# A change to a kernel

A Trainium2 kernel in raw Bass. Each change is traced through the code before it is run; then its result is given, and at the end why.

## The inputs

From the reference program:

~~~python
D_MODEL = 1024
BATCH = 1
SEQ = 512
DEPTH = 1
DEC_BATCH = 8
DEC_SEQ = 4
PAST_LEN = 2048
PAGE_SIZE = 128
HEAD_DIM = 64
N_Q_HEADS = 16
N_KV_HEADS = 2
GQA_GROUP = N_Q_HEADS // N_KV_HEADS
WINDOW = 128
ROPE_THETA = 10000.0
POOL_WIDTH = D_MODEL
POOL_WINDOWS = (2, 4, 8, 16)
N_POOL_GROUPS = len(POOL_WINDOWS)
POOL_GROUP_WIDTH = POOL_WIDTH // N_POOL_GROUPS
POOL_STATE_LEN = max(POOL_WINDOWS) - 1
N_EXPERT_GROUPS = 4
EXPERTS_PER_GROUP = 8
N_EXPERTS = N_EXPERT_GROUPS * EXPERTS_PER_GROUP
TOP_K_INNER = 2
D_EXPERT = 512
MOE_BLOCK = 128
RMS_EPS = 1e-6
Q_W = N_Q_HEADS * HEAD_DIM
KV_W = N_KV_HEADS * HEAD_DIM
OFF_K = Q_W
OFF_V = OFF_K + KV_W
OFF_U = OFF_V + KV_W
OFF_GA = OFF_U + POOL_WIDTH
OFF_GP = OFF_GA + D_MODEL
IN_W = OFF_GP + D_MODEL
kernel_name = 'hybrid_swa_sink_pool_hmoe_step'
_drawn_inputs = setup_inputs
def setup_inputs(seed: int = 0) -> dict:
    key = jax.random.key(seed)
    ks = jax.random.split(key, 24)
    L = DEPTH
    C = POOL_GROUP_WIDTH
    nrm = lambda k, shape, scale: jax.random.normal(k, shape, jnp.float32) * scale
    return {
        'x_prompt': nrm(ks[0], (BATCH, SEQ, D_MODEL), 1.0),
        'x_sample': nrm(ks[1], (DEC_BATCH, DEC_SEQ, D_MODEL), 1.0),
        'cache_k': nrm(ks[2], (L, DEC_BATCH, WINDOW, N_KV_HEADS, HEAD_DIM), 1.0),
        'cache_v': nrm(ks[3], (L, DEC_BATCH, WINDOW, N_KV_HEADS, HEAD_DIM), 1.0),
        'state_pool': nrm(ks[4], (L, DEC_BATCH, POOL_STATE_LEN, POOL_WIDTH), 1.0),
        'norm_mix_g': 1.0 + nrm(ks[5], (L, D_MODEL), 0.05),
        'w_in': nrm(ks[6], (L, D_MODEL, IN_W), D_MODEL ** -0.5),
        'q_norm_g': 1.0 + nrm(ks[7], (L, HEAD_DIM), 0.05),
        'k_norm_g': 1.0 + nrm(ks[8], (L, HEAD_DIM), 0.05),
        'attn_sinks': nrm(ks[9], (L, N_Q_HEADS), 1.0),
        'w_attn_branch': nrm(ks[10], (L, Q_W, D_MODEL), Q_W ** -0.5),
        'pool_mix_w': nrm(ks[11], (L, N_POOL_GROUPS, C, C), C ** -0.5),
        'pool_scale': 1.0 + nrm(ks[12], (L, POOL_WIDTH), 0.1),
        'w_pool_branch': nrm(ks[13], (L, POOL_WIDTH, D_MODEL), POOL_WIDTH ** -0.5),
        'w_out': nrm(ks[14], (L, D_MODEL, D_MODEL), D_MODEL ** -0.5),
        'norm_ffn_g': 1.0 + nrm(ks[15], (L, D_MODEL), 0.05),
        'w_route_group': nrm(ks[16], (L, D_MODEL, N_EXPERT_GROUPS), D_MODEL ** -0.5),
        'b_route_group': nrm(ks[17], (L, N_EXPERT_GROUPS), 0.01),
        'w_route_expert': nrm(ks[18], (L, D_MODEL, N_EXPERTS), D_MODEL ** -0.5),
        'b_route_expert': nrm(ks[19], (L, N_EXPERTS), 0.01),
        'w_expert_gate': nrm(ks[20], (L, N_EXPERTS, D_MODEL, D_EXPERT), D_MODEL ** -0.5),
        'w_expert_up': nrm(ks[21], (L, N_EXPERTS, D_MODEL, D_EXPERT), D_MODEL ** -0.5),
        'w_expert_down': nrm(ks[22], (L, N_EXPERTS, D_EXPERT, D_MODEL), D_EXPERT ** -0.5),
    }
def setup_inputs(seed=0):
    import zlib
    import numpy as np
    out = dict(_drawn_inputs(seed))
    spreads = {}
    factors = {'q_norm_g': 3.873, 'attn_sinks': 4.606, 'b_route_group': 6.363, 'b_route_expert': 5.149}
    for name, (base, spread) in spreads.items():
        noise = np.random.default_rng([zlib.crc32(name.encode()), seed]).standard_normal(out[name].shape)
        drawn = base * np.exp(spread * noise) if base else spread * noise
        out[name] = __import__('jax').numpy.asarray(drawn.astype(out[name].dtype))
    for name, factor in factors.items():
        out[name] = (out[name] * factor).astype(out[name].dtype)
    return out
~~~

## The kernel

This version passes the check below. Parts that the changes do not touch are left out, as marked.

~~~python
from contextlib import ExitStack
import numpy as np
import concourse.bass as bass
from concourse import mybir
ALU = mybir.AluOpType
ACT = mybir.ActivationFunctionType
AX_X = mybir.AxisListType.X
F32 = mybir.dt.float32
BF16 = mybir.dt.bfloat16
U32 = mybir.dt.uint32
I32 = mybir.dt.int32
P = 128
D = 1024
KD = D // P
SEQ = 512
DEC_B, DEC_S = 8, 4
DEC = DEC_B * DEC_S
T = SEQ + DEC
NT = 5
ROWS = [P, P, P, P, DEC]
HALF = T // 2
PAST_LEN = 2048
HD = 64
NKV, NI = 2, 8
# ... lines 25 to 30 left out
NG, EG = 4, 8
NE = NG * EG
DE = 512
JX, JH = D // P, DE // P
C = 64
# ... lines 36 to 42 left out
ORDER = [4, 0, 1, 2, 3]
# ... lines 44 to 46 left out
CONST = {}
# ... lines 48 to 51 left out
    CONST[_name] = (_at, _n)
    _at += _n
NCONST = _at
# ... lines 55 to 95 left out
def build(nc, a, o):
    with ExitStack() as ctx:
        def sb(name, shape, dt=F32):
            return ctx.enter_context(nc.sbuf_tensor(name, shape, dt))
        def sem(name):
            return ctx.enter_context(nc.semaphore(name))
        const = sb("const", [P, NCONST])
        cbf = sb("cbf", [P, 2 * P], BF16)
        g_mix = sb("g_mix", [P, KD])
        g_ffn = sb("g_ffn", [P, 2, KD])
# ... lines 106 to 113 left out
        stat = sb("stat", [P, 3, NT])
# ... lines 115 to 118 left out
        arena = sb("arena", [P, ARENA])
        def split(v, shape):
            if len(shape) == 1:
                return v
            names = "abcd"[:len(shape)]
            return v.rearrange(f"p ({' '.join(names)}) -> p {' '.join(names)}", **dict(zip(names, shape)))
        def area(at, *shape):
            n = int(np.prod(shape))
            assert at + n <= ARENA
            return split(arena[:, at:at + n], shape)
# ... lines 129 to 152 left out
        u_decT = area(47616, KD, DEC)
        x_cols = [area(19584 + t * D, KD, ROWS[t]) for t in range(NT)]
        x_first = [area(27200 + t * D, D) for t in range(NT)]
        rot = area(11968, 4, NT, HD)
        g_qk = area(13248, 2, HD)
        x_sq = area(13376, D)
# ... lines 159 to 164 left out
        kcT = area(7616, DEC_B, P + DEC)
        vc_rows = area(8896, DEC_B, P)
        probs = [area(at, 2048) for at in (11968, 23936)]
        probsT = [area(at, 512) for at in (14016, 14528, 25984, 26496)]
# ... lines 169 to 175 stand in the diff
        w_route = area(14592, KD, NG + NE)
        SCRATCH, SCRATCH_END = 14880, 15232
        x2T = [area(49280 + 512 * c, 4, P) for c in range(2)]
        dec_x2T = area(49280, KD, DEC)
        CHUNK_AT = [19584 + 4096 * c for c in range(7)] + [0, 4096, 15232]
        EARLY = 7
        x_rows = [area(8192 + s * D, D) for s in range(2)]
        y_rows = [area(10240 + s * D, D) for s in range(2)]
        xT = [area(13568 + s * 512, JX, C) for s in range(2)]
# ... lines 185 to 187 left out
        LIST, LIST_END = 50304, 50688
        part_logits = area(LIST, NT - 1, NG + NE)
        OV = 11264
        one_hot_bf = sb("one_hot_bf", [P, NT, NE], BF16)
# ... lines 192 to 197 left out
        list_i = sb("list_i", [C, NE], U32)
# ... lines 199 to 203 left out
        ps = ctx.enter_context(nc.psum_tensor("ps", [P, 8, 512], F32))
        def cc(name, *shape):
            at, n = CONST[name]
            return split(const[:, at:at + n], shape or (n,))
        ident = cc("ident")
        before_bf, ones_bf = (cbf[:, n * P:(n + 1) * P] for n in range(2))
# ... lines 210 to 275 left out
        out_ready = sem("out_ready")
        x2_ready = sem("x2_ready")
# ... lines 278 to 281 left out
        turned = sem("turned")
# ... lines 283 to 288 left out
        hn_ready = sem("hn_ready")
        logit_ready = sem("logit_ready")
        gexp_ready = sem("gexp_ready")
        choice_ready = sem("choice_ready")
        count_ready = sem("count_ready")
        hit_ready = sem("hit_ready")
        list_ready = sem("list_ready")
# ... lines 296 to 301 stand in the diff
        item_own = sem("item_own")
        xe_ready = sem("xe_ready")
        xe_taken = sem("xe_taken")
# ... lines 305 to 316 left out
        y_start = [sem(f"y_start{t}") for t in range(NT)]
# ... lines 318 to 345 left out
        def blocks(n):
            at = entry_words(entry(n))
# ... lines 348 to 372 left out
        at = [SCRATCH]
        def take(*shape):
            n = int(np.prod(shape))
            at[0] += n
            assert at[0] <= SCRATCH_END
            return area(at[0] - n, *shape)
        logits = take(NG + NE)
        g_tmp, g_pen = take(NG), take(NG)
        allowed, e_tmp = take(NG, EG), take(NG, EG)
        wide = take(2, NE)
# ... lines 383 to 389 stand in the diff
            return half_no(j, 1)
# ... lines 391 to 397 stand in the diff
            return 3 * NE - 1 if e == NE - 1 else 3 * e + 4
        chunk_of = {}
        for e in range(NE):
            chunk_of[up_no(e, 0)], chunk_of[up_no(e, 1)], chunk_of[down_no(e)] = (0, e), (1, e), (2, e)
        def w_up(n):
            return area(CHUNK_AT[n % N_CHUNK], JX // 2, 2, DE)
        def w_down(n):
            return area(CHUNK_AT[n % N_CHUNK], JH, D)
# ... lines 406 to 409 left out
        def _(sp):
# ... lines 411 to 418 left out
            sp.dma_start(const[:, 0:NFIRST], a["const"][:, 0:NFIRST]).then_inc(ident_in, 16)
# ... lines 420 to 427 left out
            sp.dma_start(x_first[3], a["x"][3 * P:SEQ, :]).then_inc(x_in[3], 16)
            for q in range(4):
                sp.dma_start(x_first[4][DEC * q:DEC * (q + 1), :], a["x"][SEQ:, :]).then_inc(x_in[4], 16)
            sp.dma_start(const[:, NFIRST:], a["const"][:, NFIRST:]).then_inc(const_in, 16)
# ... lines 432 to 434 left out
            sp.dma_start(r_bias[:, 0:NG], a["b_group"].partition_broadcast(P)).then_inc(const_in, 16)
            sp.dma_start(r_bias[:, NG:], a["b_expert"].partition_broadcast(P)).then_inc(const_in, 16)
# ... lines 437 to 443 left out
            sp.dma_start(uT[:, :, UP + SEQ:], a["state_T"]).then_inc(state_in, 16)
# ... lines 445 to 462 left out
            for kk in range(2):
                sp.dma_start(w_out[kk], a["w_out"][kk]).then_inc(wo_in, 16)
            sp.dma_start(w_route[:, :, 0:NG], k_major(a["w_group"])).then_inc(route_in, 16)
            sp.dma_start(w_route[:, :, NG:], k_major(a["w_expert"])).then_inc(route_in, 16)
# ... lines 467 to 473 stand in the diff
                if part < 2:
                    sp.dma_start(w_up(n), a["w_gu"][expert_at(e), part]).then_inc(chunk_in[n % N_CHUNK], 16)
                else:
                    sp.dma_start(w_down(n), a["w_ed"][expert_at(e)]).then_inc(chunk_in[n % N_CHUNK], 16)
            def start_y(j):
                t = ORDER[j]
                sp.wait_ge(x2_ready, last_half(j) + 1)
                sp.dma_start(o["y"][t * P:t * P + ROWS[t], :], x[t][0:ROWS[t], :]).then_inc(y_start[t], 16)
            sp.wait_ge(unit_merged, 8)
            for n in range(2):
                load_chunk(n)
# ... lines 485 to 504 stand in the diff
                sp.wait_ge((ga_used, gu_ready, dn_ready)[part], e + 1)
                load_chunk(n)
# ... lines 507 to 520 left out
        def _(pool):
# ... lines 522 to 537 left out
            pool.dma_start(o["ks"][:, WIN - DEC_S:, :], k_rows[0:DEC, 4, :]).then_inc(kv_out, 16)
            pool.dma_start(o["vs"][:, WIN - DEC_S:, :], v_rows[0:DEC, 4, :]).then_inc(kv_out, 16)
# ... lines 540 to 543 left out
            pool.dma_start(o["up_T"], uT[:, :, UP + SEQ - UP:UP + SEQ]).then_inc(nu_out, 16)
            pool.tensor_copy(split(u_decT.rearrange("p k n -> p (k n)"), (KD, DEC_B, DEC_S)),
                             uT[:, :, UP + SEQ:].rearrange("p k (b u) -> p k b u", b=DEC_B)[:, :, :, UP:]).then_inc(u_dec_copied, 1)
            pool.wait_ge(u_dec_copied, 1)
            pool.dma_start(o["us_T"], u_decT).then_inc(nu_out, 16)
            for j, t in enumerate(ORDER[:NT - 1]):
                pool.wait_ge(hn_ready, j + 1)
                pool.dma_start(hn_rows[t * P:t * P + ROWS[t], :], xn[j % 2][0:ROWS[t], :]).then_inc(hn_out[j % 2], 16)
            def gather_x(index, s):
                pool.indirect_dma_start(
                    out=x_rows[s][0:C, :], out_offset=None, in_=hn_rows,
                    in_offset=bass.IndirectOffsetOnAxis(ap=index, axis=0),
                    bounds_check=T - 1, oob_is_err=False).then_inc(x_full[s], 16)
            def add_y(index, s):
                pool.indirect_dma_start(
                    out=o["y"], out_offset=bass.IndirectOffsetOnAxis(ap=index, axis=0),
                    in_=y_rows[s][0:C, :], in_offset=None, compute_op=ALU.add,
                    bounds_check=T - 1, oob_is_err=False).then_inc(y_out[s], 16)
# ... lines 562 to 575 stand in the diff
                if e >= 4:
                    for q in range(2):
                        pool.wait_ge(y_taken[q], e - 3)
                    add_y(list_i[:, e - 4:e - 3], e % 2)
            pool.wait_ge(item_ready, 1)
            n_item = pool.value_load(n_item_i[0:1, 0:1], min_val=0, max_val=NOV)
            with pool.If(n_item > 0):
                pool.wait_ge(y_out[1], 16 * (NE // 2))
                with pool.Fori(0, n_item) as i:
# ... lines 585 to 588 left out
                    gather_x(item_list_i[:, :], 0)
# ... lines 590 to 594 left out
        def _(act):
# ... lines 596 to 598 left out
            def root(t):
                act.wait_ge(x_in[t], 16 if t < NT - 1 else 64)
                act.activation(x_sq, x_first[t], ACT.Square, accum_out=stat[:, 0, t:t + 1]).then_inc(ssq_ready, 1)
# ... lines 602 to 606 left out
            for n in range(3 * NT):
# ... lines 608 to 623 left out
                elif u == 0:
                    act.wait_ge(zeros_set, 4)
                    for v in range(NKV):
                        rows = slice(64 + 32 * v, 96 + 32 * v)
# ... lines 628 to 649 left out
            def take_c12(n):
                m, bank = tiles_of(n)[0], banks(n)[0]
                act.wait_ge(prod_ready, done[(n, "3")])
                if kind(n) == U:
# ... lines 654 to 656 left out
                    copy(split(uT[:, m, UP + SEQ:], (DEC_B, USEG))[:, :, UP:],
                         split(ps[:, bank, SEQ - HALF:HALF], (DEC_B, DEC_S))).then_inc(c12_act, 1)
# ... lines 659 to 690 left out
            def take_heads(i):
                act.wait_ge(o_ready, i + 1)
                if i == DECODE:
                    out = attnT[:, :, SEQ:].rearrange("p i (b s) -> p b i s", s=DEC_S)
                    copy(out, split(ps[:, 5, 0:256], (DEC_B, NI, DEC_S))).then_inc(o_taken, 1)
                    return
                b, g = group(i)[0:2]
                copy(attnT[:, 4 * g:4 * g + 4, b * P:(b + 1) * P], split(ps[:, 5, :], (4, P))).then_inc(o_taken, 1)
# ... lines 699 to 769 left out
            def square(j, c):
                t = ORDER[j]
                r, cols = ROWS[t], slice(0, D) if j == 0 else slice(c * 512, (c + 1) * 512)
                act.wait_ge(x2_ready, half_no(j, c) + 1)
# ... lines 774 to 776 left out
            def root2(j):
# ... lines 778 to 782 left out
                act.activation(stat[0:r, 1, t:t + 1], ssq[0:r, 0 if j == 0 else 1, t:t + 1], ACT.Sqrt,
                               bias=eps[0:r, :] if j == 0 else half_ms[0:r, t:t + 1], scale=1.0 / D).then_inc(root2_ready, 1)
            def take_turned(h):
                act.wait_ge(turned, h + 1)
                above(act, logit_ready, h - 1)
                if h == 0:
                    copy(dec_x2T, split(ps[:, 4, 0:KD * DEC], (KD, DEC))).then_inc(x2T_taken, 1)
                    return
                copy(x2T[(h - 1) % 2], split(ps[:, 4, :], (4, P))).then_inc(x2T_taken, 1)
            def normalised(j):
# ... lines 793 to 795 left out
                act.activation(xn[j % 2][0:r, :], x[t][0:r, :], ACT.Copy, scale=stat[0:r, 2, t:t + 1]).then_inc(hn_ready, 1)
# ... lines 797 to 803 left out
            for j in range(1, NT):
                square(j, 1)
                root2(j)
                if j < NT - 1:
                    take_turned(half_no(j, 1))
                normalised(j)
            act.wait_ge(choice_ready, NT)
            act.activation(g_exp, g_diff, ACT.Exp)
            act.activation(e_exp, e_diff, ACT.Exp).then_inc(gexp_ready, 1)
            def take_hidT(e, s):
                act.wait_ge(hidT_ready, e + 1)
                copy(hidT[s], split(ps[:, 4 + s, 0:JH * C], (JH, C))).then_inc(hidT_taken, 1)
# ... lines 816 to 823 left out
            def step(e, k, half):
                s = k % 2
                take_hidT(e - 1, 1 - s)
                do_silu(e, s)
                take_y(e - 1, 1 - s, half - (1 - s))
            for t in range(2, NT):
                act.wait_ge(y_start[t], 16)
            do_silu(0, 0)
            for k in range(1, 1 + UNROLL):
                step(k, k, k // 2)
            with act.Fori(1, STEPS) as it:
                for k in range(1, 1 + UNROLL):
                    step(it * UNROLL + k, k, it * (UNROLL // 2) + k // 2)
# ... lines 837 to 847 left out
        def _(dve):
# ... lines 849 to 853 left out
            def over(v, n):
                return v.unsqueeze(2).to_broadcast((v.shape[0], v.shape[1], n))
            def across(v, n):
                return v.unsqueeze(1).to_broadcast((v.shape[0], n, v.shape[1]))
            tt, ts, stt = dve.tensor_tensor, dve.tensor_scalar, dve.scalar_tensor_tensor
            dve.wait_ge(g_in, 16)
            def gained(t):
                r, at = ROWS[t], t * P
                dve.wait_ge(xT_in[t], 16)
                tt(hU[:, :, at:at + r], x_cols[t], over(g_mix[:], r), ALU.mult).then_inc(hT_ready, 1)
            def inverse(t):
                dve.wait_ge(root_ready, t + 1)
                dve.reciprocal(stat[:, 2, t:t + 1], stat[:, 1, t:t + 1]).then_inc(rstd_ready, 1)
# ... lines 867 to 890 left out
                dve.tensor_copy(before_bf, cc("before"))
# ... lines 892 to 896 left out
            def scale_hT(t):
                r, at = ROWS[t], t * P
                dve.wait_ge(rb_ready, 1)
                rb = ps[:, 2 + t // 4, (t % 4) * P:(t % 4) * P + r]
                tt(hT[:, :, at:at + r], hU[:, :, at:at + r], across(rb, KD), ALU.mult).then_inc(hT_scaled, 1)
# ... lines 902 to 907 left out
            def last_sums(b, at):
                dve.wait_ge(tsum_ready, at + 2)
                tt(b["t2"], b["22"], b["t1"], ALU.subtract).then_inc(tsum_ready, 1)
                dve.wait_ge(tsum_ready, at + 3)
                tt(b["t4"], b["21"], b["t2"], ALU.subtract).then_inc(tsum_ready, 1)
            def take_rotT(n):
                u, t = n // NT, tile_of[n]
                r, at = ROWS[t], t * P
# ... lines 916 to 997 left out
            def gated(n, m, h, value):
                cols = slice(h * HALF, (h + 1) * HALF)
# ... lines 1000 to 1005 left out
            def take_c22(n):
# ... lines 1007 to 1010 left out
                if kind(n) == U:
# ... lines 1012 to 1014 left out
                    tt(split(uT[:, m, UP + SEQ:], (DEC_B, USEG))[:, :, UP:], split(xx[:, SEQ - HALF:], (DEC_B, DEC_S)),
                       split(y[:, SEQ - HALF:], (DEC_B, DEC_S)), ALU.add).then_inc(c22_taken, 1)
# ... lines 1017 to 1073 left out
            def maxima(i, v):
                dve.wait_ge(s_ready, i + 1)
                if i == DECODE:
                    link(dve.memset(d_probs[:, :, 160:256], 0.0))
                    tt(d_probs[:, :, 0:160], ps[:, 0:4, 0:160], cc("dec_mask", 4, 160), ALU.add).then_inc(s_taken, 1)
# ... lines 1079 to 1081 left out
                    ts(d_stat[:, 2, :], d_stat[:, 0, :], dec_sink[:, 0:1], None, ALU.add).then_inc(nmax_ready, 1)
                    return
                s, (b, g, w, tiles) = i % 2, group(i)
                p, cols = probs[s][:, 4 * v * w:4 * (v + 1) * w], slice(4 * v, 4 * v + 4)
                tt(split(p, (2, 2, w)), ps[:, 2 * v:2 * v + 2, 0:2 * w].rearrange("p b (i k) -> p b i k", i=2),
                   cc("band")[:, 2 * P - w:].unsqueeze(1).unsqueeze(1).to_broadcast((P, 2, 2, w)), ALU.add).then_inc(s_taken, 1)
# ... lines 1088 to 1090 left out
                tt(a_stat[:, s, 2, cols], a_stat[:, s, 0, cols], neg_sink[:, g, v, :], ALU.subtract).then_inc(nmax_ready, 1)
            def normalise(i, v):
                dve.wait_ge(exp_ready, first_half[i] + v + 1)
                if i == DECODE:
# ... lines 1095 to 1097 left out
                    tt(d_probs[:, :, 0:160], d_probs[:, :, 0:160], over(d_stat[:, 1, :], 160), ALU.mult).then_inc(p_ready, 1)
                    return
                s, w, cols = i % 2, group(i)[2], slice(4 * v, 4 * v + 4)
                link(tt(a_stat[:, s, 1, cols], a_stat[:, s, 1, cols], a_stat[:, s, 3, cols], ALU.add))
                dve.reciprocal(a_stat[:, s, 1, cols], a_stat[:, s, 1, cols]).then_inc(inv_ready, 1)
# ... lines 1103 to 1113 left out
            dve.tensor_copy(kcT[:, :, P:], kT[:, SEQ:].unsqueeze(1).to_broadcast((P, DEC_B, DEC))).then_inc(own_keys, 1)
# ... lines 1115 to 1158 left out
            def add_out(j, c):
                t = ORDER[j]
                r, h = ROWS[t], half_no(j, c)
                dve.wait_ge(x_again[t], 16)
# ... lines 1163 to 1169 stand in the diff
                ins.then_inc(x2_ready, 1)
            def half_mean(j):
                t = ORDER[j]
                r = ROWS[t]
                dve.wait_ge(ssq2_ready, half_no(j, 0) + 1)
                ts(half_ms[0:r, t:t + 1], ssq[0:r, 0, t:t + 1], 1.0 / D, EPS, ALU.mult, ALU.add).then_inc(half_ms_ready, 1)
            def inverse2(j):
                t = ORDER[j]
                r = ROWS[t]
                dve.wait_ge(root2_ready, j + 1)
                dve.reciprocal(stat[0:r, 2, t:t + 1], stat[0:r, 1, t:t + 1]).then_inc(rstd2_ready, 1)
            def choice(j):
                t = ORDER[j]
                r = ROWS[t]
                lg, g_t, pen, allow, e_t = (v[0:r] for v in (logits, g_tmp, g_pen, allowed, e_tmp))
                gm, gb, m1, b1, m2, b2 = (v[0:r, :] for v in (g_max, g_best, e_max1, e_best1, e_max2, e_best2))
                gl, el = lg[:, 0:NG], split(lg[:, NG:], (NG, EG))
                g_rank, e_rank = cc("group_rank")[0:r, :], split(cc("expert_rank")[0:r, :], (NG, EG))
                hots = [pick[0:r, c, t, 1, :].rearrange("p (e g) -> p g e", g=NG) for c in range(2)]
# ... lines 1189 to 1191 left out
                if j > 0:
                    base = part_logits[0:r, t, :]
                    link(stt(base, base, stat[0:r, 2, t:t + 1], r_bias[0:r, :], ALU.mult, ALU.add))
                dve.wait_ge(logit_ready, last_half(j) + 1)
                stt(lg, ps[0:r, 6, t * 36:(t + 1) * 36], stat[0:r, 2, t:t + 1], base, ALU.mult, ALU.add)\
# ... lines 1197 to 1199 left out
                link(stt(g_t, gl, gm, g_rank, ALU.is_equal, ALU.mult))
                link(dve.tensor_reduce(gb, g_t, AX_X, ALU.max))
                link(ts(pen, g_t, gb, NEVER, ALU.not_equal, ALU.mult))
                link(tt(allow, el, over(pen, EG), ALU.add))
                link(dve.tensor_reduce(m1, flat_allow, AX_X, ALU.max))
                link(stt(e_t, allow, m1, e_rank, ALU.is_equal, ALU.mult))
                link(dve.tensor_reduce(b1, flat_e, AX_X, ALU.max))
                link(ts(hots[0], e_t, b1, None, ALU.is_equal))
                link(stt(allow, hots[0], NEVER, allow, ALU.mult, ALU.add))
                link(dve.tensor_reduce(m2, flat_allow, AX_X, ALU.max))
                link(stt(e_t, allow, m2, e_rank, ALU.is_equal, ALU.mult))
                link(dve.tensor_reduce(b2, flat_e, AX_X, ALU.max))
                link(ts(hots[1], e_t, b2, None, ALU.is_equal))
                ts(g_diff[0:r, t, :], gl, gm, None, ALU.subtract)
# ... lines 1214 to 1229 stand in the diff
            link(dve.memset(e_diff, 0.0))
            add_out(0, 0)
            inverse2(0)
# ... lines 1233 to 1239 left out
            for j in range(1, NT):
                add_out(j, 1)
                if j == 1:
                    dve.wait_ge(logit_ready, NT)
                    dve.tensor_copy(part_logits, split(ps[:, 6, 36 * NT:36 * (2 * NT - 1)], (NT - 1, NG + NE))).then_inc(first_logits, 1)
                    dve.wait_ge(first_logits, 1)
                if j == NT - 1:
                    dve.wait_ge(turned, last_half(j) + 1)
                    dve.tensor_copy(x2T[1], split(ps[:, 4, :], (4, P))).then_inc(x2T_last, 1)
                inverse2(j)
                if j > 1:
# ... lines 1251 to 1256 stand in the diff
            link(dve.tensor_reduce(g_share, g_exp, AX_X, ALU.add))
            link(dve.reciprocal(g_share, g_share))
            link(ts(w_second, e_exp, 1.0, None, ALU.add))
            link(dve.reciprocal(w_second, w_second))
            link(tt(w_first, g_share, w_second, ALU.mult))
            link(tt(w_second, w_first, e_exp, ALU.mult))
            for c, w in enumerate((w_first, w_second)):
                ins = tt(pick[:, c, :, 1, :], pick[:, c, :, 1, :], over(w, NE), ALU.mult)
            ins.then_inc(hit_ready, 1)
            dve.wait_ge(list_ready, 2)
            link(dve.tensor_copy(list_w[:], ps[0:C, 4, 0:NE]))
            dve.wait_ge(count_ready, 1)
            link(dve.tensor_copy(count[:], ps[:, 7, 256:256 + NE]))
            def exclusive_sum(out, v, cum):
                link(dve.memset(cum[0][:, 0:NE], 0.0))
                link(dve.memset(cum[1][:, 0:NE], 0.0))
                link(dve.tensor_copy(cum[0][:, NE:], v))
                n, s = 1, 0
                while n < NE:
# ... lines 1276 to 1284 stand in the diff
                    .then_inc(hid_ready, 1)
            def take_y(e, s, turn):
                dve.wait_ge(dn_ready, e + 1)
# ... lines 1288 to 1290 left out
            def column(table, e):
                return table[0:C, e:e + 1] if isinstance(e, int) else table[0:C, bass.ds(e, 1)]
            def step(e, k, half, last=False):
                s = k % 2
                hidden(e, s, column(list_w, e))
                if not last:
                    take_x(e + 1, 1 - s)
                if not isinstance(e, int) or e > 0:
                    take_y(e - 1, 1 - s, half - (1 - s))
            def list_items():
                at = [LIST]
                def take(*shape):
                    n = int(np.prod(shape))
                    at[0] += n
                    return area(at[0] - n, *shape)
                more, before, base = (take(NE) for _ in range(3))
                cums = [take(2 * NE) for _ in range(2)]
                steps, total = take(NOV), take(1)
                assert at[0] <= LIST_END
                for t in range(2, NT):
                    dve.wait_ge(y_start[t], 16)
                edges_at = CONST["cos"][0]
                edges = split(const[:, edges_at:edges_at + NE * 8], (NE, 8))
                sel, tmp = (area(OV + c * NOV * NE, NOV, NE) for c in range(2))
                link(tt(edges, over(count[:], 8), across(cc("chunk_edge"), NE), ALU.is_gt))
                link(dve.tensor_reduce(more, edges, AX_X, ALU.add))
                exclusive_sum(before, more, cums)
                link(ts(base, before, -float(C), float(C), ALU.mult, ALU.add))
                link(tt(sel, over(cc("item"), NE), across(before, NOV), ALU.is_ge))
                link(tt(before, before, more, ALU.add))
                link(tt(tmp, over(cc("item"), NE), across(before, NOV), ALU.is_lt))
                link(tt(sel, sel, tmp, ALU.mult))
                for c, v in enumerate((cc("expert_id"), base)):
                    link(tt(tmp, sel, across(v, NOV), ALU.mult))
                    link(dve.tensor_reduce(item[:, c, :], tmp, AX_X, ALU.add))
                link(ts(steps, cc("item"), float(C), None, ALU.mult))
                link(tt(item[:, 1, :], item[:, 1, :], steps, ALU.add))
# ... lines 1328 to 1334 stand in the diff
                step(k, k, k // 2)
            with dve.Fori(1, STEPS) as it:
                for k in range(1, 1 + UNROLL):
# ... lines 1338 to 1340 left out
            def list_item(i):
# ... lines 1342 to 1344 left out
                for c in range(2):
                    ts(item_rank[:, c, :], rank[:, c, :], chunk, None, ALU.subtract).then_inc(item_own, 1)
                    dve.wait_ge(item_own, i * N_ITEM + (c * 2 + 1))
                    tt(hit[:, c], across(cc("place"), NT), over(item_rank[:, c, :], C), ALU.is_equal).then_inc(item_own, 1)
                dve.wait_ge(item_own, i * N_ITEM + 4)
                dve.sem_inc(hit_ready, 1)
                dve.wait_ge(list_ready, i + 3)
                for c, out in enumerate((item_list_i, item_list_w)):
                    stt(item_tmp[:], cc("expert_id")[0:C, :], item[0:C, 0, bass.ds(i, 1)],
                        ps[0:C, 0, c * NE:(c + 1) * NE], ALU.is_equal, ALU.mult).then_inc(item_own, 1)
# ... lines 1355 to 1357 left out
                    ts(out[:], item_row[:], float(NOBODY) if c == 0 else 0.0, None, ALU.add).then_inc(item_own, 1)
# ... lines 1359 to 1370 left out
        def _(pe):
            mm, transpose = pe.matmul, pe.transpose
            def rotT(n):
# ... lines 1374 to 1379 left out
                if u == 0:
                    transpose(ps[:, n % 2, 0:r], k_rows[0:r, t, :], ident[0:r, 0:r]).then_inc(rotT_ready, 1)
# ... lines 1382 to 1423 left out
            def product(n, q):
# ... lines 1425 to 1462 left out
                for k in range(4):
                    ins = mm(out, w[:, k, :], tokens[:, k, :], start=k == 0 and q in "127", stop=k == 3,
                             skip_group_check=q not in "127")
# ... lines 1466 to 1480 left out
            def scores(i):
# ... lines 1482 to 1484 left out
                if i == DECODE:
                    pe.wait_ge(cache_in, 32)
                    pe.wait_ge(own_keys, 1)
                    for v in range(NKV):
                        rows = slice(64 * v, 64 * v + 64)
# ... lines 1490 to 1497 left out
                for j in range(4):
                    for v in range(NKV):
                        rows = slice(64 * v, 64 * v + 64)
# ... lines 1501 to 1503 left out
            def probsT_turn(k):
# ... lines 1505 to 1510 left out
                for j in range(4):
                    if i == DECODE:
                        rows = d_probs[:, 2 * kb + j // 2, (j % 2) * P:(j % 2 + 1) * P]
                    else:
                        rows = split(probs[i % 2][:, 0:8 * w], (NKV, 4, w))[:, v, j, kb * P:(kb + 1) * P]
                    ins = transpose(ps[:, 4 - 4 * (k % 2), j * P:(j + 1) * P], rows, ident)
                ins.then_inc(pT_ready, 1)
            def mixed_values(i):
                above(pe, o_taken, i)
                if i == DECODE:
                    for g in range(4):
# ... lines 1522 to 1524 left out
                        for v in range(NKV):
                            rows = slice(64 * v, 64 * v + 64)
                            mm(split(ps[rows, 5, 64 * g:64 * g + 64], (2, 32)), v_rows[:, 4, rows],
                               split(fresh, (2, 64))[:, :, 32 * v:32 * v + 32], start=True, stop=False)
                            for bb in range(2):
                                b, at = 2 * g + bb, 32 * (2 * bb + v)
# ... lines 1531 to 1535 left out
                for kb in range(len(tiles)):
                    for v in range(NKV):
                        k, rows = first_turn[i] + v * len(tiles) + kb, slice(64 * v, 64 * v + 64)
# ... lines 1539 to 1587 left out
            product(N_UNIT - 1, "4")
            def dec_out():
                for k in range(KD):
# ... lines 1591 to 1597 stand in the diff
                j, c = half_of(h)
                t = ORDER[j]
                if ks[0] == 0:
                    above(pe, x2_ready, h - 3)
                for k in ks:
                    ins = mm(ps[:, out_bank(h), :], merged[:, k, t * P:(t + 1) * P], w_out[c][:, k, :],
                             start=k == 0, stop=k == KD - 1)
                if ks[-1] == KD - 1:
                    ins.then_inc(out_ready, 1)
            def turn(h):
                pe.wait_ge(x2_ready, h + 1)
                above(pe, x2T_taken, h)
                if h == 0:
                    for k in range(KD):
                        ins = transpose(ps[:, 4, k * DEC:(k + 1) * DEC], x[NT - 1][0:DEC, k * P:(k + 1) * P], ident[0:DEC, 0:DEC])
                else:
                    j, c = half_of(h)
                    t = ORDER[j]
                    for k in range(4):
                        ins = transpose(ps[:, 4, k * P:(k + 1) * P], x[t][:, (4 * c + k) * P:(4 * c + k + 1) * P], ident)
                ins.then_inc(turned, 1)
            def route(h):
# ... lines 1620 to 1630 left out
                at = 36 * t if c == 1 else 36 * (NT + t)
                ks = range(KD) if h == 0 else range(4 * c, 4 * c + 4)
                for k in ks:
                    rows = dec_x2T[:, k, :] if h == 0 else x2T[(h - 1) % 2][:, k % 4, :]
# ... lines 1635 to 1637 left out
            def tile_ranks(j):
                t = ORDER[j]
                above(pe, hit_ready, j)
                for i in range(j):
                    mm(ps[0:ROWS[t], 7, t * NE:(t + 1) * NE], ones_bf[0:ROWS[ORDER[i]], 0:ROWS[t]],
                       one_hot_bf[0:ROWS[ORDER[i]], ORDER[i], :], start=i == 0, stop=False)
                pe.wait_ge(choice_ready, j + 1)
                mm(ps[0:ROWS[t], 7, t * NE:(t + 1) * NE], before_bf[0:ROWS[t], 0:ROWS[t]], one_hot_bf[0:ROWS[t], t, :],
                   start=j == 0, stop=True).then_inc(rank_ready, 1)
            def tile_list(j):
                t = ORDER[j]
                r = ROWS[t]
                pe.wait_ge(hit_ready, j + 1)
                for c in range(2):
                    ins = mm(ps[0:C, 5, 0:NE], hit[0:r, c, t, :], pick[0:r, c, t, 0, :], start=j == 0 and c == 0,
                             stop=j == NT - 1 and c == 1)
                if j == NT - 1:
                    ins.then_inc(list_ready, 1)
# ... lines 1656 to 1661 stand in the diff
                half_out(h, (2, 3))
                if h > NT + 1:
                    tile_ranks(h - NT - 1)
                route(h - 1)
# ... lines 1666 to 1683 stand in the diff
                        r = ROWS[t]
# ... lines 1685 to 1692 stand in the diff
            def turn_x(e, s, full):
                before_transposing(x_full[s], full)
                rows = x_rows[s][0:C, :].rearrange("c (p j) -> c j p", j=JX)
                for j in range(JX):
                    ins = transpose(ps[:, s, j * C:(j + 1) * C], rows[:, j, :], ident[0:C, 0:C])
                ins.then_inc(xe_ready, 1)
            def gate_up(e, s, n, more):
                pe.wait_ge(xe_taken, e + 1)
                for h, used in enumerate((ga_used, gu_ready)):
                    pe.wait_ge(chunk_in[(n + h) % N_CHUNK], chunk_landed(n + h) + more)
                    w = w_up(n + h)
                    for jj in range(JX // 2):
                        j = h * (JX // 2) + jj
# ... lines 1706 to 1711 stand in the diff
                for j in range(JH):
                    ins = transpose(ps[:, 4 + s, j * C:(j + 1) * C], rows[:, j, :], ident[0:C, 0:C])
                ins.then_inc(hidT_ready, 1)
            def down(e, s, n, more):
                pe.wait_ge(hidT_taken, e + 1)
                pe.wait_ge(chunk_in[n % N_CHUNK], chunk_landed(n) + more)
                for q in range(2):
                    above(pe, y_taken[q], e - 1)
                for j in range(JH):
                    for q in range(2):
                        ins = mm(ps[64 * q:64 * q + C, 6 + s, :], hidT[s][:, j, :], w_down(n)[:, j, 512 * q:512 * q + 512],
                                 start=j == 0, stop=j == JH - 1)
# ... lines 1724 to 1737 stand in the diff
            with pe.Fori(1, STEPS) as it:
                for k in range(1, 1 + UNROLL):
                    step(it * UNROLL + k, k, it * (UNROLL // 2) + k // 2, it * (16 * 3 * UNROLL // N_CHUNK))
            e = NE - 1
            step(e, e, e // 2, 0, last=True)
            turn_hid(e, 1)
            down(e, 1, down_no(e), 0)
            filled = -(-3 * NE // N_CHUNK)
            pe.wait_ge(item_ready, 1)
            n_item = pe.value_load(n_item_i[0:1, 0:1], min_val=0, max_val=NOV)
            with pe.If(n_item > 0):
# ... lines 1749 to 1755 stand in the diff
def kernel(x_prompt, x_sample, cache_k, cache_v, state_pool, norm_mix_g, w_in, q_norm_g, k_norm_g, attn_sinks,
           w_attn_branch, pool_mix_w, pool_scale, w_pool_branch, w_out, norm_ffn_g, w_route_group,
           b_route_group, w_route_expert, b_route_expert, w_expert_gate, w_expert_up, w_expert_down):
# ... lines 1759 to 1762 left out
    by_column = [w_cols[:, :, U_OFF:GA_OFF], w_cols[:, :, GA_OFF:GP_OFF], w_cols[:, :, GP_OFF:],
                 f(w_pool_branch)[0].reshape(KD, P, D).transpose(1, 0, 2),
                 f(w_attn_branch)[0].reshape(NKV, NI, HD, D).transpose(0, 2, 1, 3).reshape(P, KD, D)]
    arrays = {
        "x": np.concatenate([f(x_prompt).reshape(SEQ, D), f(x_sample).reshape(DEC, D)]),
        "cache_k": f(cache_k).reshape(DEC_B, WIN, P), "cache_v": f(cache_v).reshape(DEC_B, WIN, P),
        "cache_kT": f(cache_k).reshape(DEC_B, WIN, P).transpose(2, 0, 1),
        "state": f(state_pool).reshape(DEC_B, PAST_U, D),
# ... lines 1771 to 1773 left out
        "xd_T": f(x_sample).reshape(DEC, KD, P).transpose(2, 1, 0),
# ... lines 1775 to 1809 left out
~~~

## The check

Each version is built for the chip and then run in the instruction-level simulator with its race detector on. The run must end, and the outputs must be finite and agree with the reference within bounds. A version can fail by a data race, a semaphore race, a deadlock, NaN or inf, wrong values, a read of memory that it has not written, or a refusal by the build. The simulator fills memory that was never written with NaN and refuses most reads of bytes that still belong to an earlier tile.

## Change 1, to the kernel above

~~~diff
--- before.py
+++ after.py
@@ -169,7 +169,9 @@
         d_probs = area(11968, 4, 256)
         w_out = [area(4096 * c, KD, 512) for c in range(2)]
         x_at = [area(8192 + s * D, D) for s in range(4)]
-        x = [x_at[0], x_at[1], x_at[2], x_at[3], x_at[3]]
+        x = x_at + [const[:, CONST["cos"][0]:CONST["cos"][0] + D]]
+        pick_at = [const[:, CONST["before"][0] + t * C:CONST["before"][0] + (t + 1) * C] for t in range(NT)]
+        zero_row = area(50304 + (NT - 1) * (NG + NE), P)
         pick = area(12288, 2, NT, 2, NE)
         hit = area(12928, 2, NT, C)
         xn = [area(at, D) for at in (13568, 48256)]
@@ -296,6 +298,9 @@
         rows_listed = sem("rows_listed")
         hn_out = [sem(f"hn_out{s}") for s in range(2)]
         hn_last = sem("hn_last")
+        zero_row_set = sem("zero_row_set")
+        pick_scaled = sem("pick_scaled")
+        picked = sem("picked")
         item_ready = sem("item_ready")
         chunk_in = [sem(f"chunk_in{s}") for s in range(N_CHUNK)]
         x_full = [sem(f"x_full{s}") for s in range(2)]
@@ -383,7 +388,7 @@
         g_max, g_best, e_max1, e_best1, e_max2, e_best2 = (take(1) for _ in range(6))
         g_diff, g_exp = take(NT, NG), take(NT, NG)
         e_diff, e_exp = take(NT), take(NT)
-        g_share, w_first, w_second = (take(NT) for _ in range(3))
+        g_share, w_first, w_second, first_scale = (take(NT) for _ in range(4))
         def half_no(j, c):
             return 0 if j == 0 else (NT - 1) * c + j
         def last_half(j):
@@ -391,7 +396,7 @@
         def half_of(h):
             return ((h - 1) % (NT - 1) + 1, (h - 1) // (NT - 1)) if h else (0, 1)
         def out_bank(h):
-            return h % 4
+            return (h - 1) % 4 if h else 3
         def up_no(e, h):
             return h if e == 0 else 3 * e - 1 + h
         def down_no(e):
@@ -467,7 +472,7 @@
             sp.dma_start(g_ffn[:], a["g_ffn"]).then_inc(gffn_in, 16)
             def load_x(t):
                 sp.dma_start(x[t][0:ROWS[t], :], a["x"][t * P:t * P + ROWS[t], :]).then_inc(x_again[t], 16)
-            for t in ORDER[:4]:
+            for t in ORDER:
                 load_x(t)
             def load_chunk(n):
                 part, e = chunk_of[n]
@@ -485,20 +490,16 @@
             start_y(0)
             for n in range(2, EARLY):
                 load_chunk(n)
-            sp.wait_ge(y_start[ORDER[0]], 16)
-            sp.wait_ge(turned, 1)
-            sp.wait_ge(hn_ready, 1)
-            load_x(ORDER[4])
+            sp.wait_ge(out_ready, half_no(NT - 1, 0) + 1)
+            load_chunk(EARLY)
             for j in range(1, NT - 1):
                 start_y(j)
-            sp.wait_ge(out_ready, half_no(NT - 1, 0) + 1)
-            load_chunk(EARLY)
-            start_y(NT - 1)
+            sp.wait_ge(out_ready, half_no(NT - 1, 1) + 1)
+            load_chunk(EARLY + 1)
             sp.wait_ge(hn_ready, NT)
             t = ORDER[NT - 1]
             sp.dma_start(hn_rows[t * P:t * P + ROWS[t], :], xn[(NT - 1) % 2][0:ROWS[t], :]).then_inc(hn_last, 16)
-            load_chunk(EARLY + 1)
-            sp.wait_ge(x_full[0], 16)
+            start_y(NT - 1)
             load_chunk(EARLY + 2)
             for n in range(N_CHUNK, 3 * NE):
                 part, e = chunk_of[n - N_CHUNK]
@@ -562,14 +563,15 @@
             pool.wait_ge(hn_out[0], 32)
             pool.wait_ge(hn_out[1], 32)
             pool.wait_ge(hn_last, 16)
-            for t in range(2):
+            for t in range(3):
                 pool.wait_ge(y_start[t], 16)
+            pool.wait_ge(xe_ready, 1)
             pool.wait_ge(rows_listed, 1)
-            for e in range(2):
-                gather_x(list_i[:, e:e + 1], e)
-            for t in range(2, NT):
+            gather_x(list_i[:, 1:2], 1)
+            gather_x(list_i[:, 2:3], 0)
+            for t in range(3, NT):
                 pool.wait_ge(y_start[t], 16)
-            for e in range(2, NE + 4):
+            for e in range(3, NE + 4):
                 if e < NE:
                     pool.wait_ge(xe_ready, e - 1)
                     gather_x(list_i[:, e:e + 1], e % 2)
@@ -1163,7 +1165,7 @@
                 dve.wait_ge(out_ready, h + 1)
                 if j == 0:
                     for q, cols in enumerate(slice(at, at + D // 4) for at in range(0, D, D // 4)):
-                        ins = tt(x[t][0:r, cols], ps[DEC * q:DEC * (q + 1), 0, 0:D // 4], x[t][0:r, cols], ALU.add)
+                        ins = tt(x[t][0:r, cols], ps[DEC * q:DEC * (q + 1), out_bank(0), 0:D // 4], x[t][0:r, cols], ALU.add)
                 else:
                     cols = slice(c * 512, (c + 1) * 512)
                     ins = tt(x[t][0:r, cols], ps[0:r, out_bank(h), :], x[t][0:r, cols], ALU.add)
@@ -1214,16 +1216,26 @@
                 tt(e_diff[0:r, t:t + 1], m2, m1, ALU.subtract)
                 tt(one_hot_bf[0:r, t, :], pick[0:r, 0, t, 1, :], pick[0:r, 1, t, 1, :], ALU.add).then_inc(choice_ready, 1)
                 ts(pick[0:r, :, t, 0, :], pick[0:r, :, t, 1, :], cc("token")[0:r, t:t + 1], None, ALU.mult)
+                dve.wait_ge(choice_ready, j + 1)
+                ts(first_scale[0:r, t:t + 1], one_hot_bf[0:r, t, 0:1], stat[0:r, 2, t:t + 1], None, ALU.mult)\
+                    .then_inc(pick_scaled, 1)
             def hits(j):
                 t = ORDER[j]
                 r = ROWS[t]
                 dve.wait_ge(rank_ready, j + 1)
+                dve.wait_ge(pick_scaled, j + 1)
+                ts(pick_at[t][0:r, :], cc("place")[0:r, :], ps[0:r, 7, t * NE:t * NE + 1], first_scale[0:r, t:t + 1],
+                   ALU.is_equal, ALU.mult).then_inc(picked, 1)
                 link(tt(wide[0:r], pick[0:r, :, t, 1, :], across(ps[0:r, 7, t * NE:(t + 1) * NE], 2), ALU.mult))
                 link(dve.tensor_reduce(rank[0:r, :, t], wide[0:r], AX_X, ALU.add))
                 tt(hit[0:r, :, t, :], across(cc("place")[0:r, :], 2), over(rank[0:r, :, t], C), ALU.is_equal).then_inc(hit_ready, 1)
+            def take_x(e, s):
+                dve.wait_ge(xe_ready, e + 1)
+                tt(xT[s], split(ps[:, s, :], (JX, C)), over(g_ffn[:, 1, :], C), ALU.mult).then_inc(xe_taken, 1)
             dve.wait_ge(gffn_in, 16)
             dve.wait_ge(route_in, 32)
             tt(w_route, w_route, over(g_ffn[:, 0, :], NG + NE), ALU.mult).then_inc(route_scaled, 1)
+            dve.memset(zero_row[0:1, :], 0.0).then_inc(zero_row_set, 1)
             dve.memset(rank[:], 0.0)
             dve.memset(pick[:, :, NT - 1], 0.0)
             dve.memset(g_diff, 0.0)
@@ -1251,6 +1263,7 @@
                     hits(j - 1)
                 choice(j)
             hits(NT - 1)
+            take_x(0, 0)
             dve.wait_ge(list_ready, 1)
             ts(list_i[:], ps[0:C, 5, 0:NE], float(NOBODY), None, ALU.add).then_inc(rows_listed, 1)
             dve.wait_ge(gexp_ready, 1)
@@ -1276,9 +1289,6 @@
                     link(tt(cum[1 - s][:, NE:], cum[s][:, NE:], cum[s][:, NE - n:2 * NE - n], ALU.add))
                     n, s = 2 * n, 1 - s
                 link(tt(out, cum[s][:, NE:], v, ALU.subtract))
-            def take_x(e, s):
-                dve.wait_ge(xe_ready, e + 1)
-                tt(xT[s], split(ps[:, s, :], (JX, C)), over(g_ffn[:, 1, :], C), ALU.mult).then_inc(xe_taken, 1)
             def hidden(e, s, weight):
                 dve.wait_ge(silu_ready, e + 1)
                 stt(hid[s][0:C, :], ps[0:C, 2 + s, :], weight, silu[s][0:C, :], ALU.mult, ALU.mult)\
@@ -1328,7 +1338,6 @@
                 link(dve.tensor_copy(item_i[:], item[:, 0, :]))
                 link(dve.tensor_reduce(total, more, AX_X, ALU.add))
                 dve.tensor_copy(n_item_i[:], total).then_inc(item_ready, 1)
-            take_x(0, 0)
             step(0, 0, 0)
             list_items()
             for k in range(1, 1 + UNROLL):
@@ -1591,7 +1600,7 @@
                     if k == KD - 2:
                         pe.wait_ge(unit_merged, 8)
                     for q in range(4):
-                        ins = mm(ps[DEC * q:DEC * (q + 1), 0, 0:D // 4], merged[:, k, SEQ:], w_out[q // 2][:, k, q % 2 * 256:(q % 2 + 1) * 256],
+                        ins = mm(ps[DEC * q:DEC * (q + 1), out_bank(0), 0:D // 4], merged[:, k, SEQ:], w_out[q // 2][:, k, q % 2 * 256:(q % 2 + 1) * 256],
                                  start=k == 0, stop=k == KD - 1)
                 ins.then_inc(out_ready, 1)
             def half_out(h, ks):
@@ -1656,6 +1665,20 @@
             pe.wait_ge(wo_in, 32)
             pe.wait_ge(unit_merged, 7)
             dec_out()
+            def clear_rows():
+                pe.wait_ge(zero_row_set, 1)
+                pe.wait_ge(x2_ready, half_no(1, 1) + 1)
+                for q in range(4):
+                    mm(ps[:, 0, q * P:(q + 1) * P], zero_row[0:1, :], ident[0:1, :], start=True, stop=True)
+            def pick_rows(j, *js):
+                t = ORDER[j]
+                r = ROWS[t]
+                pe.wait_ge(picked, j + 1)
+                rows = x[t][0:r, :].rearrange("c (p j) -> c j p", j=JX)
+                for jj in js:
+                    ins = mm(ps[:, 0, jj * C:(jj + 1) * C], rows[:, jj, :], pick_at[t][0:r, :], start=False, stop=True,
+                             skip_group_check=True)
+                return ins
             for h in range(1, 2 * NT - 1):
                 half_out(h, (0, 1))
                 turn(h - 1)
@@ -1666,18 +1689,25 @@
                 half_out(h, (4, 5, 6, 7))
                 if h == 3:
                     tile_ranks(0)
-                if h in (5, 7, 8):
-                    tile_list({5: 0, 7: 1, 8: 2}[h])
+                if h == 5:
+                    tile_list(0)
+                if h == 7:
+                    tile_list(1)
+                    clear_rows()
+                    pick_rows(0, 0, 1, 2, 3)
+            pick_rows(0, 4, 5, 6, 7)
             turn(2 * NT - 2)
             tile_ranks(NT - 2)
+            pick_rows(1, 0, 1, 2)
             route(2 * NT - 2)
+            pick_rows(1, 3, 4, 5, 6, 7)
+            tile_list(2)
+            pick_rows(2, *range(JX))
             tile_list(NT - 2)
+            pick_rows(3, *range(JX))
             tile_ranks(NT - 1)
+            pick_rows(NT - 1, *range(JX)).then_inc(xe_ready, 1)
             tile_list(NT - 1)
-            for t in range(NT):
-                r = ROWS[t]
-                ins = mm(ps[:, 7, 256:256 + NE], ones_bf[0:r, :], one_hot_bf[0:r, t, :], start=t == 0, stop=t == NT - 1)
-            ins.then_inc(count_ready, 1)
             def list_rows(out, first, n):
                 for c in range(2):
                     for t in range(NT):
@@ -1685,8 +1715,13 @@
                         ins = mm(out, hit[0:r, c, t, :], pick[0:r, c, t, first:first + n, :],
                                  start=c == 0 and t == 0, stop=c == 1 and t == NT - 1)
                 ins.then_inc(list_ready, 1)
-            pe.wait_ge(hit_ready, NT + 1)
-            list_rows(ps[0:C, 4, 0:NE], 1, 1)
+            def list_weights():
+                for t in range(NT):
+                    r = ROWS[t]
+                    ins = mm(ps[:, 7, 256:256 + NE], ones_bf[0:r, :], one_hot_bf[0:r, t, :], start=t == 0, stop=t == NT - 1)
+                ins.then_inc(count_ready, 1)
+                pe.wait_ge(hit_ready, NT + 1)
+                list_rows(ps[0:C, 4, 0:NE], 1, 1)
             def before_transposing(sem, value):
                 pe.wait_ge(sem, value)
                 pe.sem_inc(passed_pe, 1)
@@ -1706,6 +1741,8 @@
                         mm(ps[0:C, 2 + s, :], xT[s][:, j, :], w[:, jj, 0, :], start=j == 0, stop=j == JX - 1)
                         ins = mm(ps[64:64 + C, 2 + s, :], xT[s][:, j, :], w[:, jj, 1, :], start=j == 0, stop=j == JX - 1)
                     ins.then_inc(used, 1)
+                    if h == 0 and isinstance(e, int) and e == 0:
+                        list_weights()
             def turn_hid(e, s):
                 before_transposing(hid_ready, e + 1)
                 rows = hid[s][0:C, :].rearrange("c (p j) -> c j p", j=JH)
@@ -1724,14 +1761,15 @@
                 ins.then_inc(dn_ready, 1)
             def step(e, k, half, more, last=False):
                 s = k % 2
+                if isinstance(e, int) and e == 0:
+                    gate_up(0, 0, up_no(0, 0), 0)
+                    turn_x(1, 1, 16)
+                    return
                 if not last:
-                    turn_x(e + 1, 1 - s, (half + 1 + s) * 16)
-                if not isinstance(e, int) or e > 0:
-                    turn_hid(e - 1, 1 - s)
+                    turn_x(e + 1, 1 - s, (half + 1) * 16)
+                turn_hid(e - 1, 1 - s)
                 gate_up(e, s, up_no(k, 0), more)
-                if not isinstance(e, int) or e > 0:
-                    down(e - 1, 1 - s, down_no(k - 1), more)
-            turn_x(0, 0, 16)
+                down(e - 1, 1 - s, down_no(k - 1), more)
             step(0, 0, 0, 0)
             for k in range(1, 1 + UNROLL):
                 step(k, k, k // 2, 0)
@@ -1749,7 +1787,7 @@
                 with pe.Fori(0, n_item) as i:
                     pe.wait_ge(hit_ready, i + (NT + 2))
                     list_rows(ps[0:C, 0, 0:2 * NE], 0, 2)
-                    turn_x(i + NE, 0, i * 16 + 16 * (NE // 2 + 1))
+                    turn_x(i + NE, 0, i * 16 + 16 * (NE // 2))
                     gate_up(i + NE, 0, 0, i * 16 + 16 * filled)
                     turn_hid(i + NE, 0)
                     down(i + NE, 0, 2, i * 16 + 16 * filled)
~~~

### Trace

1. Hunks in order.
- `x[4]` moves from `x_at[3]` to 1024 `const` words from `CONST["cos"]`. New `pick_at[t]`: 64 words each from `CONST["before"]`. New `zero_row`: arena 50448 to 50576.
- New semaphores `zero_row_set`, `pick_scaled`, `picked`.
- New scratch `first_scale`, 5 words.
- `out_bank(h)` becomes `(h-1)%4`, with h = 0 on bank 3.
- SP loads all five `x` tiles at once.
- SP tail: chunks 7, 8, 9 move earlier, and the waits on `y_start[4]`, `turned`, `hn_ready` 1 and `x_full[0]` go.
- Pool: expert 0 is no longer gathered; expert 1 goes to slot 1, expert 2 to slot 0; the loop starts at 3.
- DVE `add_out(0)` reads `out_bank(0)`.
- DVE `choice` writes `first_scale`; `hits` writes `pick_at[t]` from PSUM bank 7.
- `zero_row` memset; `take_x(0, 0)` moves up to just after `hits(NT - 1)`.
- PE `dec_out` writes bank 3; new `clear_rows` and `pick_rows` on bank 0; `list_weights` moves inside `gate_up(0)`; `x_full` counts change.

2. Scratch. 36 + 8 + 64 + 64 + 6 + 40 + 10 + 20 = 248 words against 15232 − 14880 = 352, so `take` holds. `zero_row` ends at 50576, below `LIST_END` 50688. It starts where `part_logits` ends (50304 + 144).

3. `out_bank`. Halves: h = 0 on bank 3; h = 1..4 on 0, 1, 2, 3; h = 5..8 on 0, 1, 2, 3.
- Bank 3 is reused by h = 4 behind `above(pe, x2_ready, h - 3)`, read as a wait for value 1, which is `add_out(0, 0)`.
- Bank 0 is reused at h = 5 with value 2, `add_out(1, 0)`.
- `clear_rows` waits `x2_ready` ≥ `half_no(1, 1) + 1` = 6, the read of h = 5, the last DVE read of bank 0 before `take_x`.
- The prior users of bank 3 before `dec_out` are in left-out lines.

4. Accumulation on bank 0. Four `start=True` matmuls write 128 columns each on 128 partitions. The Trainium skill, "PSUM — Partial Sum Buffer", states that each such matmul clears the written-bits of the whole bank but not the data. After q = 3, columns 0..383 hold zeros with bits clear and columns 384..511 hold zeros with bits set. `pick_rows(0, jj)` overwrites or adds onto zero, with the same result, and sets the bits. Later tiles add. Every jj 0..7 is covered for j = 0..4, so the sum is complete.

5. Values. `ps[0:r, 7, t*NE]` is the rank in expert 0. `first_scale` is the one-hot times `stat[:, 2, t]`. So `pick_at[t]` is rstd at the token's place, and the product equals the transposed normalised row that `turn_x` produced, with the same `"c (p j) -> c j p"` layout. Both pointer scalars are fp32. One is in PSUM, which is legal for DVE.

6. `x_full` counts. Slot 0 now receives experts 2, 4, … and slot 1 receives 1, 3, ….
- `step(0)` waits 16 on slot 1.
- `step(1)`: half 0, expert 2, slot 0, wait 16, its first gather.
- `step(2)`: half 1, expert 3, wait 32.
- `step(30)`: expert 31, wait 256, the 16th gather on slot 1.
- Slot 0 ends at 15 gathers, 240, so item 0 waits 256 = `16 * (NE // 2)`. The counts agree.
- `xe_ready` reaches 1 from `pick_rows(4)` and 2 from `turn_x(1)`. The pool's wait `e - 1` = 2 at e = 3 frees slot 1.

7. `x_rows` over `x`. Slot 0 is 8192 (`x[0]`) and slot 1 is 9216 (`x[1]`). PE now reads `x[t]` in `pick_rows`; the gathers wait `xe_ready` 1, raised by the last such matmul, and `y_start[0..1]`. `y_rows` (`x[2]`, `x[3]`) are written after expert 0, later than that matmul. `edges` over `x[4]` is written in `list_items`, after `take_x(0, 0)` and `y_start[4]`.

8. Chunk 8 at 4096 overwrites `w_out[1]`, last read by h = 8. It waits `out_ready` ≥ 9, which closes it. Chunk 7 at 0 waits `out_ready` ≥ 5, the last read of `w_out[0]` being h = 4. Chunk 9 at 15232..19328 lies past the scratch and loses the `x_full[0]` wait; it still follows `hn_ready` 5. Its earlier tenant is not printed.

9. `list_weights` placement. The PE path is `gate_up(0)`, `xe_taken` 1, first half, count matmuls, `hit_ready` 6. The DVE path is `take_x(0, 0)`, `list_ready` 1, `gexp_ready`, then `hit_ready` 6, none of which needs the second half. No cycle forms. Bank 4 was last read by the `x2T_last` copy, and bank 7 by `hits(4)`, both before `xe_taken` 1.

10. Does `pick_at` overwrite `before` or its neighbours in use? `before_bf` is copied early, long before `hits(0)`. The span is 320 words, and `x[4]` spans 1024. The `CONST` table is left out, as are the waits ahead of the early `load_x(4)` against the readers of `cos`.

11. Neighbours of the new DVE instructions. `first_scale` waits `choice_ready` j+1 for `one_hot_bf`, and `pick_at` waits `pick_scaled`. The read of `stat[:, 2, t]` follows `inverse2` through the linked chain in `choice`. `hits` reads bank 7 twice; is PE writing bank 7 then? `tile_ranks(j+1)` waits `above(pe, hit_ready, j+1)`, raised at the end of `hits(j)`, after both reads.

12. Who orders `zero_row`? The memset writes arena 50448..50576 on partition 0 behind `gffn_in` and `route_in`. `u_decT` is `area(47616, KD, DEC)`, 256 words, and `x2T[1]` ends at 50304; neither reaches it. `list_items` reuses 50304 onward after `step(0)`, long after `clear_rows`, through `xe_ready`. Earlier tenants of those bytes are not printed.

13. `xT[0]` is 13568..14080, the bytes of `xn[0]` (13568..14592). `normalised(4)` writes `xn[0]`, and SP's DMA to `hn_rows` reads it, raising `hn_last`. Before the change, `take_x(0, 0)` waited `xe_ready` 1 from `turn_x(0)`, which waited `x_full[0]`, whose gather followed `pool.wait_ge(hn_last, 16)`. Is that chain still there? Now `xe_ready` 1 comes from `pick_rows(4)`, which waits only `picked` 5, from `hits(4)`, `rank_ready` 5 and `choice(4)`. None of the printed waits involves `hn_last`, `hn_out[0]` or `hn_ready` 5. The DVE write of `xT[0]` is therefore unordered against ACT's `normalised(4)` write and the DMA read of `xn[0]`. The Trainium skill, "DMA: Bandwidth & Descriptors", names the completion semaphore as the ordering an author has for a DMA. `xT[1]` (14080..14592) stays safe, since gather 1 follows `hn_last`.

14. Weighing. Counts, banks and accumulation close, and no deadlock shows. The fault in the printed lines is step 13: the moved `take_x(0, 0)` writes 13568..14080 on all partitions with no path from `hn_last`, and the missing order holds on every schedule. The items resting on left-out lines (steps 3, 8, 10, 12) do not bear on the verdict. The forecast is a data race in SBUF between `xT[0]` and `xn[0]`.

Verdict before the run: it fails with a data race (chance of passing: 12 in 100).

### Result

The version failed with a data race.

~~~text
RaceCondition: Single-core race (core 0)
WRITE(arena) without proper synchronization with prior op READ(arena) that updates hn_last to 16, but this WRITE only waited on hn_last >= 0. The prior op is SDMA packets on HWDGE queue of SP (qSPDynamicHW) engines 0,1,2,3,4,5,6,7,8,9,10,11,12,13,14,15 (#74 on engine 0).
Prior Instruction I-158 :  SP DMACopy wait:S[hn_ready]>=5 out=[dt.float32@hn_rows_set+393216:[[1024, 128], [1, 1024]]] in=[dt.float32@arena_set+13568:[[50688, 128], [1, 1024]]] queue=qSPDynamicHW mode=Copy oob_is_err=True cce_op=AluOpType.bypass single_packet=False ant_dge_precooked=True  update:S[hn_last]+=16
Current Instruction I-3270 : DVE TensorTensor wait:S[xe_ready]>=1 out=[dt.float32@arena_set+13568:[[50688, 128], [1, 512]]] in=[dt.float32@ps_set:[[4096, 128], [1, 512]], dt.float32@g_ffn_set+8:[[16, 128], [1, 8], [0, 64]]] op=AluOpType.mult  update:S[xe_taken]++1
~~~

## Trying a fix

Step 13 found it: I-3270, `take_x(0, 0)`, writes `xT[0]` at 13568 while I-158 may still read `xn[0]`, `hn_last` unwaited. DVE must wait for it, plus both `hn_out`, whose order the removed gather also carried; waiting before that write restores all three.

~~~diff
--- before.py
+++ after.py
@@ -1264,4 +1264,7 @@
                 choice(j)
             hits(NT - 1)
+            dve.wait_ge(hn_out[0], 32)
+            dve.wait_ge(hn_out[1], 32)
+            dve.wait_ge(hn_last, 16)
             take_x(0, 0)
             dve.wait_ge(list_ready, 1)
~~~

The full count of `hn_last` orders the DMA read, and through `hn_ready` ACT's write, before `xT[0]` is written. Each `hn_out` gets two DMAs, hence 32. Pool issues those DMAs, and SP the last one, before either needs `rows_listed`, so no cycle forms. What remains is a fault the race hid: the `const` bytes taken by `x[4]` and `pick_at`, or the earlier tenants of chunk 9, all in left-out lines. Chance of passing: 80 in 100.

The patched version passed the check.

The run confirms that the reported race is gone and that the three waits close no cycle; the patched version was not run on a chip. The wait on `hn_last` cures the fault. This run tested neither `hn_out` wait alone. `xn[1]` is 48256 to 49280, so `hn_out[1]` guards no byte of this write; whether `hn_out[0]` is needed here, or `hn_out[1]` for a later write, rests on left-out lines. Given up is the overlap of `take_x(0, 0)`, and of the `list_i` write behind it, with the copies to `hn_rows`.

## Why change 1 failed

A compute engine may overwrite a DMA's source when its write is ordered after the DMA's full completion count, by its own wait or through a chain of waits; the Trainium skill, "DMA: Bandwidth & Descriptors", names that count as the signal. Before the change the write of `xT[0]` was ordered by `pool.wait_ge(hn_last, 16)`, which stood ahead of the gather of expert 0.

On a chip nothing holds the write back, so rows of tile 3 in `hn_rows` could receive `xT[0]` data in their first 512 columns; how often is not run.

The trace in hindsight. Step 13 decided it, and it holds. Its second pair, ACT's `normalised(4)` write against `xT[0]`, is not in the report; the patched version orders it too, through `hn_ready` 5 and then `hn_last`. Steps 3, 8, 10 and 12 left questions on unprinted lines, and steps 3 and 11 read `above`, whose body is left out. The patched version keeps banks, chunk loads, `x[4]`, `pick_at` and `zero_row` unchanged, so the check accepts them; that settles nothing about the chip.

To carry over. When a change gives a semaphore a new producer, as `xe_ready` moved from a gather-fed transpose to a matmul chain, list every wait the old producer stood behind. Check each against the buffers that alias what the consumer, and the work behind it, reads or writes, above all sources of DMAs still in flight.
